# A change to a kernel

A Trainium2 kernel in raw Bass. Each change is traced through the code before it is run; then its result is given, and at the end why.

## The inputs

From the reference program:

~~~python
D_MODEL = 1024
BATCH = 1
SEQ = 1024
DEPTH = 1
HEAD_DIM = 64
N_HEADS_DIL = D_MODEL // (2 * HEAD_DIM)
N_HEADS_NA = D_MODEL // (2 * HEAD_DIM)
WIDTH_DIL = N_HEADS_DIL * HEAD_DIM
WIDTH_NA = N_HEADS_NA * HEAD_DIM
MIX_WIDTH = WIDTH_DIL + WIDTH_NA
DIL_PATTERNS = ((128, 1), (512, 4), (2048, 16))
DIL_BLOCK = 64
GRID_W = 64
NA_WIN_ROWS = 8
NA_WIN_COLS = 16
NA_Q_ROWS = 4
NA_Q_COLS = 16
NA_K_COLS = 32
N_GROUPS = 4
EXPERTS_PER_GROUP = 4
N_EXPERTS = N_GROUPS * EXPERTS_PER_GROUP
TOP_K_EXPERT = 2
D_EXPERT = 256
RMS_EPS = 1e-6
NEG_INF = -1e30
D_MIX = D_MODEL
EPS = 1e-6
GLA_HEADS = 4
GLA_DV_TOTAL = D_MIX // 2
GLA_DK_TOTAL = GLA_DV_TOTAL // 2
GLA_DK = GLA_DK_TOTAL // GLA_HEADS
GLA_DV = GLA_DV_TOTAL // GLA_HEADS
GLA_LOW_RANK = 16
GLA_GATE_NORM = 16.0
GLA_CHUNK = 64
S5_WIDTH = D_MIX // 4
S5_GROUP = 16
S5_GROUPS = S5_WIDTH // S5_GROUP
S5_STATE = 64
S5_DT_MIN = 1e-3
S5_DT_MAX = 1e-1
RG_WIDTH = D_MIX // 4
RG_HEADS = 4
RG_HEAD_DIM = RG_WIDTH // RG_HEADS
def setup_inputs(seed=0):
    out = dict(first_inputs(seed))
    for name, value in second_inputs(seed + 1).items():
        if name != "x":
            out[name + "_2"] = value
    return out
def setup_inputs(seed=0):
    import zlib
    import numpy as np
    out = dict(_drawn_inputs(seed))
    spreads = {}
    factors = {'b_group': 5.342,
     'b_router': 3.451,
     's5_lambda_re_2': 200.0,
     's5_lambda_im_2': 34.92,
     's5_log_dt_2': 30.344,
     's5_c_re_2': 21.416,
     's5_b_re_2': 8.0,
     's5_b_im_2': 8.0,
     's5_c_im_2': 8.0}
    for name, (base, spread) in spreads.items():
        noise = np.random.default_rng([zlib.crc32(name.encode()), seed]).standard_normal(out[name].shape)
        drawn = base * np.exp(spread * noise) if base else spread * noise
        out[name] = __import__('jax').numpy.asarray(drawn.astype(out[name].dtype))
    for name, factor in factors.items():
        out[name] = (out[name] * factor).astype(out[name].dtype)
    return out
~~~

## The kernel

This version passes the check below. Parts that the changes do not touch are left out, as marked.

~~~python
import concourse.bass as bass
from concourse import mybir
from contextlib import ExitStack
import numpy as np
P = 128
S = 1024
D = 1024
NT = D // P
HALF = 512
DH = 64
NH = 16
NEG = -1e30
EPS = 1e-6
SLOTS = 4
RING = 4
STRIP = 1920
NF, NI = 7 * P, 5 * P
N_EXP, N_GRP, EPG = 16, 4, 4
F_EXP = 256
NBLK = 2 * S // P + N_EXP - 1
# ... lines 21 to 29 left out
CH = 64
# ... lines 31 to 35 left out
for _name, _n in (("norm_mix", 8), ("g_out", 8), ("norm_ffn", 8), ("norm_final", 8), ("attn_norm", 8),
                  ("gk_bias", 2), ("gla_norm", 1), ("lam_re", 8), ("lam_im", 8), ("log_dt", 8), ("s5_d", 2),
# ... lines 38 to 42 left out
for _name, _n in (("ones", P), ("ident", P), ("causal", P), ("route", NT * 20), ("low", NT * 16), ("rg", 4 * P),
# ... lines 44 to 51 left out
def build(nc, xT, params, w_in, w_out, w_moe, w_in2, w_out2, w_up, w_down, dil_strip, na_strip, s5_b, s5_c, out):
    f32, i32, u32 = mybir.dt.float32, mybir.dt.int32, mybir.dt.uint32
    ALU, ACT, AX = mybir.AluOpType, mybir.ActivationFunctionType, mybir.AxisListType
    x_slots = nc.dram_tensor("x_slots", (NBLK * P, D), f32, kind="Internal").ap()
    y_slots = nc.dram_tensor("y_slots", (NBLK * P, D), f32, kind="Internal").ap()
    ctx = ExitStack()
    with ctx:
        def sb(name, shape, dt=f32):
            return ctx.enter_context(nc.sbuf_tensor(name, shape, dt))
        def sem(name):
            return ctx.enter_context(nc.semaphore(name))
        f32r = mybir.dt.float32r
        with ExitStack() as second:
            hTr = [second.enter_context(nc.sbuf_tensor(f"hT_part{t}", [P, S], f32r)) for t in range(NT)]
            Wr = [second.enter_context(nc.sbuf_tensor(f"work_part{t}", [P, S], f32r)) for t in range(37 + RING)]
        hT = sb("hT", [P, NT, S])
        W = sb("work", [P, 37, S])
        ring = sb("ring", [P, RING, NT * P])
# ... lines 70 to 81 left out
        PS = [ctx.enter_context(nc.psum_tensor(f"ps{i}", [P, S], f32)) for i in range(SLOTS)]
# ... lines 83 to 87 left out
        def par(name, c=0, n=1):
            return cst[:, PCOLS[name] + c:PCOLS[name] + c + n]
        def mat(name, c=0, n=P):
            return cst[:, MCOLS[name] + c:MCOLS[name] + c + n]
        ones, ident = mat("ones"), mat("ident")
        w_loaded = [sem(f"w_loaded{i}") for i in range(RING)]
        mm_done = sem("mm_done")
# ... lines 95 to 119 left out
        scores_ready, exp_done, pT_ready, heads_done, f_ready = (
            sem("scores_ready"), sem("exp_done"), sem("pT_ready"), sem("heads_done"), sem("f_ready"))
# ... lines 122 to 125 left out
        in2_ready = sem("in2_ready")
        qz_ready, onep_ready, s5v_ready, pool_link, s5c_ready = (sem(n) for n in ("qz_ready", "onep_ready", "s5v_ready", "pool_link", "s5c_ready"))
        conv_ready, gates_ready, tanh_ready, root_ready, ggate_ready, rg_ready = (
            sem("conv_ready"), sem("gates_ready"), sem("tanh_ready"), sem("root_ready"), sem("ggate_ready"), sem("rg_ready"))
        s5b_ready, s5bT_ready, s5x_ready, s5y_ready, s5g_ready, s5s_ready, s5_ready = (
            sem("s5b_ready"), sem("s5bT_ready"), sem("s5x_ready"), sem("s5y_ready"), sem("s5g_ready"), sem("s5s_ready"), sem("s5_ready"))
# ... lines 132 to 145 left out
        U_IN, U_OUT, U_IN2 = 0, 24, 32
        U_OUT2 = U_IN2 + 18
        U_UP = U_OUT2 + 8
        split_units = list(range(0, U_IN2)) + list(range(U_UP, len(units)))
        split_of = {u: n for n, u in enumerate(split_units)}
        at = [0]
        def take(k):
            at[0] += k
            return at[0] - k
# ... lines 155 to 157 left out
        def done(n):
            return n + 1 - sum((c["use"] < n) + (c["root_use"] < n) for c in norms)
        split_base = [0]
        xn_base = [0]
        def add_norm(src, gain, dst, scratch, tiles, use, root_use=None, parts=None):
            root_use = use + 1 if root_use is None else root_use
            norms.append(dict(src=src, gain=gain, dst=dst, scratch=scratch, tiles=tiles, use=use, sq0=sq_base[0],
# ... lines 165 to 174 left out
        Wp = [W[:, t, :] for t in range(29)]
# ... lines 176 to 179 left out
        for m in range(9):
            if m < 8:
                U_VT.append(take(1))
            if m >= 1:
                U_V.append(take(1))
        LAG_T, LAG_O = 2, 3
        NU = NH * NT
        LAG_F = 5
        use_s, use_t, use_o, use_f = {}, {}, {}, {}
        for t in range(NU + LAG_F):
            if t < NU:
                use_s[t] = take(1)
            if 0 <= t - LAG_T < NU:
                use_t[t - LAG_T] = take(1)
            if 0 <= t - LAG_O < NU:
                use_o[t - LAG_O] = take(1)
            if NU - NT <= t - LAG_F:
                use_f[t - LAG_F - (NU - NT)] = take(1)
        YHI, YLO = [Wr[t][:, :] for t in range(8)], [Wr[t][:, :] for t in (15, 8, 9, 10, 11, 12, 13, 14)]
        n_dil = add_norm(Wp[0:4], "g_out", Bp[0:4], Wp[16:19], 4, take(1), at[0] + 1, parts=(YHI[0:4], YLO[0:4]))
        n_na = add_norm(Wp[4:7] + [Wp[14]], "g_out", Bp[4:8], Wp[19:22], 4, take(1), at[0] + 1, parts=(YHI[4:8], YLO[4:8]))
        take(2)
        P_OUT = take(8)
        n_ffn = add_norm(Hp, "norm_ffn", Bp, Wp[19:22], 8, take(2))
        P_ROUTE = take(1)
        P_XTM = take(8)
        P_RANK = take(1)
        use_x, use_g, use_y, use_h = {}, {}, {}, {}
        for t in range(NBLK + 2):
            for lag, of in ((0, use_x), (1, use_g), (2, use_y), (1, use_h)):
                if 0 <= t - lag < NBLK:
                    of[t - lag] = take(1)
# ... lines 212 to 223 stand in the diff
                MAIN.append(take(1))
            if j >= 1:
                P_CX.append(take(1))
        MAIN += [take(1), take(1)]
        P_GLU = take(2)
        MAIN.append(take(1))
        n_rg = add_norm(Wp[2:4], "rg_norm", Wp[2:4], [Wp[19], Wp[20], Wp[23]], 2, take(1), at[0] + 3)
        n_s5 = add_norm(Wp[0:2], "s5_norm", Wp[0:2], [Wp[19], Wp[20], Wp[21]], 2, take(1), at[0] + 3)
        P_GK = take(2)
        take(2)
        MAIN += [take(1), take(1)]
        P_KLT = take(2)
        P_KV = take(8)
        P_SC = take(4)
        P_O, gla_sum, gla_root = {}, {}, {}
        for what, h in GLA_STEPS:
            {"o": P_O, "sum": gla_sum, "root": gla_root}[what][h] = take(1)
        n_gla = [add_norm([Wp[4 + h] if h < 2 else Wp[17 + h]], "gla_norm", [Bp[h]],
# ... lines 242 to 260 left out
        for u in range(NU):
            emptied[use_s[u]], emptied[use_t[u]], emptied[use_o[u]] = (scores_ready, u + 1), (pT_ready, u + 1), (heads_done, u + 1)
# ... lines 263 to 265 left out
        for b in range(NBLK):
            emptied[use_x[b]], emptied[use_g[b]] = (xT_ready, b + 1), (up_ready, b + 1)
            emptied[use_h[b]], emptied[use_y[b]] = (hT_ready, b + 1), (y_ready, b + 1)
        for m in range(8):
# ... lines 270 to 276 left out
            emptied[P_BU[m]] = emptied[P_BU[m] + 1] = (s5in_ready, m + 1)
            emptied[P_CX[m]] = (s5y_ready, m + 1)
        for m in range(19):
            emptied[MAIN[m]] = (in2_ready, m + 1)
        for m in range(2):
            emptied[P_S5T + m] = (s5bT_ready, m + 1)
# ... lines 283 to 285 left out
        for m in range(4):
            emptied[P_RG[m]] = (gates_ready, m + 1)
# ... lines 288 to 293 left out
        unit_use += MAIN[0:16] + MAIN[17:19]
# ... lines 295 to 298 left out
        PG_U, PG_RX, PG_RG, PG_Q, PG_K, PG_V, PG_G = 0, 2, 4, 6, 8, 10, 14
# ... lines 300 to 303 left out
        BT, YS = [Wp[27], Wp[28]], [Wp[4], Wp[5]]
# ... lines 305 to 307 left out
        RV = {"L": (0, 160), "gd": (160, 32), "oh": (192, 32), "gm": (224, 8), "gw": (232, 8), "v4": (240, 32),
              "o1": (272, 32), "o2": (304, 32), "m1": (336, 8), "m2": (344, 8), "d1": (352, 8), "w1": (360, 8),
              "w2": (368, 8), "t4": (376, 32), "v4b": (408, 32), "c4": (440, 32), "tm": (472, 8), "gs": (480, 8),
              "t5": (488, 32), "nblk": (520, 16), "ends": (536, 16), "start": (552, 16), "fe": (568, NBLK), "fq": (600, NBLK),
              "s1": (640, 128), "s2": (768, 128), "member": (896, 128), "p1": (1024, 8), "p2": (1032, 8),
              "p1i": (1040, 8), "p2i": (1048, 8), "wait_i": (1056, NBLK), "page_i": (1088, NBLK), "ends_i": (1120, 16),
              "tot": (1152, 128), "base": (1280, 144), "cmp": (1424, 16 * NBLK), "ntok": (1936, 16)}
# ... lines 315 to 327 left out
        def _(sp):
            def experts():
                for e in range(N_EXP):
                    if e == 0:
                        sp.wait_ge(mm_done, done(P_OUT + 7))
                        sp.wait_ge(heads_done, NU)
                    if e == 1:
                        sp.wait_ge(normed, n_ffn["index"] + 1)
                    if e == 2:
                        sp.wait_ge(mm_done, done(P_RANK - 1))
                    if e >= XBUF:
                        if e == XBUF:
                            sp.wait_ge(dispatch_ready, 1)
                        sp.wait_ge(blocks_done, sp.value_load(R("ends_i")[0:1, e - XBUF:e - XBUF + 1].bitcast(i32), min_val=1, max_val=NBLK + 1))
                    sp.dma_start(xw[:, (e % XBUF) * XPG * S:(e % XBUF + 1) * XPG * S], w_moe[e]).then_inc(expert_dma[e % XBUF], 16)
                    if e >= 1:
                        sp.wait_ge(expert_dma[(e - 1) % XBUF], 16 * ((e - 1) // XBUF + 1))
                        sp.sem_inc(expert_loaded, 1)
                sp.wait_ge(expert_dma[(N_EXP - 1) % XBUF], 16 * ((N_EXP - 1) // XBUF + 1))
                sp.sem_inc(expert_loaded, 1)
            for i in range(4):
                sp.dma_start(hT[:, 2 * i:2 * i + 2, :], xT[:, 2 * i:2 * i + 2, :]).then_inc(x_loaded[i], 16)
# ... lines 350 to 361 stand in the diff
                    sp.wait_ge(wlo_ready, split_of[u - RING] + 1)
                elif u >= RING:
                    sp.wait_ge(mm_done, done(unit_use[u - RING]))
                sp.dma_start(ring[:, u % RING, 0:src.shape[-1]], src).then_inc(w_loaded[u % RING], 16)
            for t in range(NT):
                sp.wait_ge(xn_ready, n_fin2["xn0"] + t + 1)
                sp.dma_start(out[:, t, :], hT[:, t, :]).then_inc(out_stored, 16)
            sp.wait_ge(out_stored, 16 * NT)
        STRIPS = [hT[:, 0:2, :].rearrange("p a b -> p (a b)")[:, 0:STRIP],
                  hT[:, 2:4, :].rearrange("p a b -> p (a b)")[:, 0:STRIP]]
        SB = [hT[:, 4, :], hT[:, 5, :], W[:, 24, :]]
        PT = [hT[:, 6, :], hT[:, 7, :]]
        @block.gpsimd
        def _(pool):
            pool.memset(epsc[:], EPS).then_inc(eps_set, 1)
            pool.memset(zeros[:], 0.0).then_inc(eps_set, 1)
            def split(n):
                u = split_units[n]
                cols = units[u].shape[-1]
                pool.wait_ge(w_loaded[u % RING], 16 * (u // RING + 1))
                if n >= 2:
                    pool.wait_ge(mm_done, done(unit_use[split_units[n - 2]]))
                w = ring[:, u % RING, 0:cols]
# ... lines 385 to 389 left out
            for h in range(NH):
# ... lines 391 to 411 left out
                if h >= 2:
                    pool.wait_ge(scores_ready, NT * (h - 1))
# ... lines 414 to 417 left out
            pool.wait_ge(slots_zeroed, 16 * NBLK)
            pool.wait_ge(mm_done, done(use_s[NU - 1]))
# ... lines 420 to 422 left out
            pool.wait_ge(heads_done, NU)
# ... lines 424 to 427 left out
            for tt in range(NT):
                pool.wait_ge(xtm_ready, tt + 1)
                for name in ("p1i", "p2i"):
                    pool.indirect_dma_start(x_slots, bass.IndirectOffsetOnAxis(ap=R(name)[:, tt:tt + 1].bitcast(u32), axis=0),
                                            Wp[tt], None, bounds_check=NBLK * P - 1, oob_is_err=True).then_inc(x_scattered, 16)
            pool.wait_ge(x_scattered, 16 * 2 * NT)
            for b in range(NBLK):
# ... lines 435 to 437 left out
            for i in range(3):
                pool.wait_ge(y_stored[i], 16 * ((NBLK - i + 2) // 3))
            pool.wait_ge(mm_done, done(use_y[NBLK - 1]))
            for tt in range(NT):
                for r, name in enumerate(("p1i", "p2i")):
# ... lines 443 to 445 left out
                    pool.indirect_dma_start(YG[k], None, y_slots, bass.IndirectOffsetOnAxis(ap=R(name)[:, tt:tt + 1].bitcast(u32), axis=0),
                                            bounds_check=NBLK * P - 1, oob_is_err=True).then_inc(y_gathered[k], 16)
# ... lines 448 to 451 left out
            def link(ins):
                links[0] += 1
                ins.then_inc(pool_link, 1)
                pool.wait_ge(pool_link, links[0])
# ... lines 456 to 470 left out
        def _(pe):
            def slot(n):
                if n >= SLOTS:
                    pe.wait_ge(*emptied[n - SLOTS])
                return PS[n % SLOTS]
            def unit(u):
                pe.wait_ge(w_loaded[u % RING], 16 * (u // RING + 1))
                return ring[:, u % RING, :]
            def column_tile(u, n, rhs, kt=NT):
                ps, w = slot(n), unit(u)
# ... lines 481 to 486 left out
            def first_pair(u, n0, n1, hi, ready, base, lo=None):
                pss = [slot(n0), slot(n1)]
# ... lines 489 to 493 left out
                last = len(hi) - 1
                for k in range(len(hi)):
                    pe.wait_ge(ready, base + k + 1)
                    w = slice(k * P, (k + 1) * P)
                    for i in range(2):
                        for half in range(2):
                            c = slice(half * HALF, (half + 1) * HALF)
                            mm = pe.matmul(pss[i][:, c], ws[i][0][:, w], hi[k][:, c], start=(k == 0), stop=(lo is None and k == last))
                            if lo is not None:
                                pe.matmul(pss[i][:, c], ws[i][0][:, w], lo[k][:, c], start=False, stop=False)
                                mm = pe.matmul(pss[i][:, c], ws[i][1][:, w], hi[k][:, c], start=False, stop=(k == last))
                        if k == last:
                            mm.then_inc(mm_done, 1)
            def parts_tile(u, n, hi, lo, ready=None, base=0):
                ps, s = slot(n), split_of[u]
# ... lines 509 to 520 left out
            def token_tile(u, n, lhs):
                ps, w = slot(n), unit(u)
# ... lines 523 to 527 left out
            def norm_sum(c):
                ps = slot(c["use"])
# ... lines 530 to 536 left out
            def norm_root(c):
                pe.wait_ge(inverse_ready, c["index"] + 1)
                ps = slot(c["root_use"])
# ... lines 540 to 552 left out
            for m in range(9):
                if m < 8:
                    parts_tile(U_IN + 16 + m, U_VT[m], *n_mix["parts"])
                if m >= 1:
                    pe.wait_ge(vT_ready, m)
                    ps = slot(U_V[m - 1])
                    for tt in range(NT):
                        mm = pe.transpose(ps[:, tt * P:(tt + 1) * P], Wp[24][:, tt * P:(tt + 1) * P], ident)
                    mm.then_inc(mm_done, 1)
            def scores(u):
                h, i = u // NT, u % NT
                k0, k1 = key_tiles(h, i)
                ps = slot(use_s[u])
# ... lines 566 to 574 left out
            def turn(u):
                k0, k1 = key_tiles(u // NT, u % NT)
                pe.wait_ge(exp_done, u + 1)
                ps = slot(use_t[u])
                for j in range(k1 - k0):
                    mm = pe.transpose(ps[:, j * P:(j + 1) * P], SB[u % 3][:, j * P:(j + 1) * P], ident)
                mm.then_inc(mm_done, 1)
            def mix(u):
# ... lines 583 to 585 left out
                ps = slot(use_o[u])
# ... lines 587 to 590 left out
            def turn_out(i):
                pe.wait_ge(heads_done, NU - NT + i + 1)
                ps = slot(use_f[i])
                for k in range(NT):
                    mm = pe.transpose(ps[:, k * P:(k + 1) * P], Bp[i][:, k * P:(k + 1) * P], ident)
                mm.then_inc(mm_done, 1)
            pe.wait_ge(qkv_ready, 24)
            for t in range(NU + LAG_F):
                if t < NU:
                    scores(t)
                if 0 <= t - LAG_T < NU:
                    turn(t - LAG_T)
                if 0 <= t - LAG_O < NU:
                    mix(t - LAG_O)
                if NU - NT <= t - LAG_F:
                    turn_out(t - LAG_F - (NU - NT))
# ... lines 607 to 610 left out
            first_pair(U_OUT, P_OUT, P_OUT + 1, YHI, xlo_ready, n_dil["lo0"], YLO)
            for m in range(2, 8):
                parts_tile(U_OUT + m, P_OUT + m, YHI, YLO)
            norm(n_ffn)
            pe.wait_ge(normed, n_ffn["index"] + 1)
            ps = slot(P_ROUTE)
# ... lines 617 to 621 left out
            for tt in range(NT):
                ps = slot(P_XTM + tt)
                for k in range(NT):
                    mm = pe.transpose(ps[:, k * P:(k + 1) * P], Bp[k][:, tt * P:(tt + 1) * P], ident)
                mm.then_inc(mm_done, 1)
            pe.wait_ge(member_ready, 1)
            ps = slot(P_RANK)
# ... lines 629 to 632 left out
            def block_x(b):
                pe.wait_ge(block_loaded[b % 2], 16 * (b // 2 + 1))
                ps = slot(use_x[b])
                for k in range(NT):
                    mm = pe.transpose(ps[:, k * P:(k + 1) * P], XB[b % 2][:, k * P:(k + 1) * P], ident)
                mm.then_inc(mm_done, 1)
            def block_g(b):
# ... lines 640 to 642 left out
                ps = slot(use_g[b])
# ... lines 644 to 647 left out
            def block_h(b):
                pe.wait_ge(up_ready, b + 1)
                ps = slot(use_h[b])
                for f in range(2):
                    mm = pe.transpose(ps[:, f * P:(f + 1) * P], HA[b % 2][:, f * P:(f + 1) * P], ident)
                mm.then_inc(mm_done, 1)
            def block_y(b):
                pe.wait_ge(hT_ready, b + 1)
                ps = slot(use_y[b])
# ... lines 657 to 661 left out
            for t in range(NBLK + 2):
                for lag, stage in ((0, block_x), (1, block_g), (2, block_y), (1, block_h)):
                    if 0 <= t - lag < NBLK:
                        stage(t - lag)
            for tt in range(NT):
                pe.wait_ge(ysum_added, tt + 1)
                ps = slot(P_YSUM + tt)
                for k in range(NT):
                    mm = pe.transpose(ps[:, k * P:(k + 1) * P], YG[(2 * tt + 1) % 4][:, k * P:(k + 1) * P], ident)
                mm.then_inc(mm_done, 1)
            norm(n_fin1)
            norm(n_att2)
            main = [0]
            def project(count=1):
                for _ in range(count):
                    m = main[0]
                    main[0] += 1
                    if m < 14:
                        column_tile(U_IN2 + m, MAIN[m], Bp)
                    elif m != 16:
                        token_tile(U_IN2 + m - (m > 16), MAIN[m], Bp)
                    else:
                        ps = slot(MAIN[m])
                        for half in range(2):
                            for k in range(NT):
                                mm = pe.matmul(ps[0:16, half * HALF:(half + 1) * HALF], mat("low", k * 16, 16),
                                               Bp[k][:, half * HALF:(half + 1) * HALF], start=(k == 0), stop=(k == NT - 1))
# ... lines 689 to 701 stand in the diff
                    ps = slot(P_RG[2 * c + gate])
                    for half in range(2):
# ... lines 704 to 710 stand in the diff
                    pe.wait_ge(in2_ready, 4)
                    for c in range(2):
                        ps = slot(P_BU[j] + c)
                        for half in range(2):
                            mm = pe.matmul(ps[:, half * HALF:(half + 1) * HALF], BT[c][:, j * P:(j + 1) * P],
                                           Wp[PG_U + j // 4][:, half * HALF:(half + 1) * HALF], start=True, stop=True)
                        mm.then_inc(mm_done, 1)
                if j < 8:
                    project()
                if j >= 1:
                    i = j - 1
                    pe.wait_ge(s5x_ready, i + 1)
                    pe.wait_ge(s5c_ready, 1)
                    r = 32 * (i % 4)
                    ps = slot(P_CX[i])
                    for half in range(2):
                        for c, x in enumerate((VR[i % 2], VI[i % 2])):
                            mm = pe.matmul(ps[r:r + 32, half * HALF:(half + 1) * HALF], cmat[:, c, i, :],
                                           x[:, half * HALF:(half + 1) * HALF], start=(c == 0), stop=(c == 1))
                    mm.then_inc(mm_done, 1)
            project(2)
            pe.wait_ge(s5g_ready, 2)
            for m in range(2):
                ps = slot(P_GLU + m)
# ... lines 735 to 739 left out
            project(1)
            norm_sum(n_rg)
            norm_sum(n_s5)
            pe.wait_ge(in2_ready, 17)
            for m in range(2):
                ps = slot(P_GK + m)
# ... lines 746 to 751 left out
            project(2)
            pe.wait_ge(gprods, 1)
            for m in range(2):
                ps = slot(P_KLT + m)
                for tt in range(NT):
                    mm = pe.transpose(ps[:, tt * P:(tt + 1) * P], Wp[PG_K + m][:, tt * P:(tt + 1) * P], ident)
                mm.then_inc(mm_done, 1)
            vv = W[:, PG_V:PG_V + 4, :].rearrange("p a (b c) -> p (a b) c", c=HALF)
            for m in range(2):
                pe.wait_ge(klT_ready, m + 1)
                for q4 in range(4):
                    ps = slot(P_KV + 4 * m + q4)
# ... lines 764 to 770 left out
            for h in range(4):
                m, r0 = h // 2, (h % 2) * DH
                ps = slot(P_SC + h)
# ... lines 774 to 778 left out
            pe.wait_ge(in2_ready, 19)
            pe.wait_ge(state_ready, 8)
            for what, h in GLA_STEPS:
# ... lines 782 to 789 left out
                ps = slot(P_O[h])
# ... lines 791 to 821 left out
        def _(act):
            links = [0]
            def link(ins):
                links[0] += 1
                ins.then_inc(act_link, 1)
                act.wait_ge(act_link, links[0])
# ... lines 828 to 834 left out
            def norm_std(c):
# ... lines 836 to 838 left out
                act.activation(std[:, c["index"] % 4, :], PS[c["use"] % SLOTS][:, 0:NT], ACT.Sqrt, bias=epsc[:],
# ... lines 840 to 843 left out
            def norm_parts(c):
                for t in range(c["tiles"]):
                    act.wait_ge(xn_ready, c["xn0"] + t + 1)
                    act.activation(c["parts"][0][t], c["dst"][t], ACT.Copy).then_inc(xhi_ready, 1)
# ... lines 848 to 854 left out
            for m in range(24):
                if m >= 16:
# ... lines 857 to 859 left out
                    act.activation(Wp[24], PS[U_VT[m - 16] % SLOTS][:, :], ACT.Copy).then_inc(vT_ready, 1)
                n = U_QKV[m] if m < 16 else U_V[m - 16]
                act.wait_ge(mm_done, done(n))
                ps = PS[n % SLOTS]
# ... lines 864 to 868 left out
                act.activation(dst, src, ACT.Copy, scale=DH ** -0.5 if m < 8 else 1.0).then_inc(qkv_ready, 1)
            def expo(u):
                k0, k1 = key_tiles(u // NT, u % NT)
                act.wait_ge(scores_ready, u + 1)
# ... lines 873 to 875 left out
            def copy_pT(u):
# ... lines 877 to 881 left out
                act.activation(PT[u % 2][:, 0:(k1 - k0) * P], PS[n % SLOTS][:, 0:(k1 - k0) * P], ACT.Copy).then_inc(pT_ready, 1)
            def copy_f(i):
                act.wait_ge(mm_done, done(use_f[i]))
                ps = PS[use_f[i] % SLOTS]
                act.activation(W[:, 0:7, i * P:(i + 1) * P], ps[:, 0:7 * P].rearrange("p (k n) -> p k n", n=P), ACT.Copy)
                act.activation(Wp[14][:, i * P:(i + 1) * P], ps[:, 7 * P:8 * P], ACT.Copy).then_inc(f_ready, 1)
            for t in range(NU + LAG_F):
                if t < NU:
                    expo(t)
                if 0 <= t - LAG_T < NU:
                    copy_pT(t - LAG_T)
                if NU - NT <= t - LAG_F:
                    copy_f(t - LAG_F - (NU - NT))
# ... lines 895 to 907 left out
            for tt in range(NT):
                act.wait_ge(mm_done, done(P_XTM + tt))
                act.activation(Wp[tt], PS[(P_XTM + tt) % SLOTS][:, :], ACT.Copy).then_inc(xtm_ready, 1)
            act.wait_ge(x_scattered, 16 * 2 * NT)
            def block_xT(b):
# ... lines 913 to 915 left out
                act.activation(XT[b % 2], PS[use_x[b] % SLOTS][:, :], ACT.Copy).then_inc(xT_ready, 1)
            def block_silu(b):
# ... lines 918 to 920 left out
                act.activation(SG[b % 2], PS[use_g[b] % SLOTS][:, 0:F_EXP], ACT.Silu).then_inc(silu_ready, 1)
# ... lines 922 to 924 left out
            for t in range(NBLK + 3):
                for lag, stage in ((0, block_xT), (1, block_silu), (3, block_store)):
                    if 0 <= t - lag < NBLK:
# ... lines 928 to 932 left out
                act.wait_ge(xn_ready, n_fin1["xn0"] + t + 1)
            norm(n_att2, fin1_gate)
            act.wait_ge(normed, n_att2["index"] + 1)
            dsts = [Wp[PG_RX], Wp[PG_RX + 1], Wp[PG_U], Wp[PG_U + 1], Wp[PG_RG], Wp[PG_RG + 1], Wp[PG_Q], Wp[PG_Q + 1],
                    Wp[PG_K], Wp[PG_K + 1]] + [Wp[PG_G + j] for j in range(4)]
            vdst = W[:, PG_V:PG_V + 4, :].rearrange("p a (b c) -> p (a b) c", c=HALF)
            main = [0]
            def take_out(count=1):
                for _ in range(count):
                    m = main[0]
                    main[0] += 1
                    act.wait_ge(mm_done, done(MAIN[m]))
                    ps = PS[MAIN[m] % SLOTS]
                    if m < 14:
                        dst, src = dsts[m], ps[:, :]
                    elif m != 16:
                        v = m - 14 - (m > 16)
                        dst, src = vdst[:, :, v * P:(v + 1) * P], ps[:, :].rearrange("p (a b) -> p a b", a=NT)
                    else:
# ... lines 952 to 961 stand in the diff
                    act.wait_ge(mm_done, done(n))
                    act.activation(Wp[(23 if gate else 21) + c], PS[n % SLOTS][:, :], ACT.Sigmoid,
# ... lines 964 to 976 stand in the diff
                act.activation(Wp[c], YS[c], ACT.Gelu_apprx_tanh).then_inc(s5g_ready, 1)
            act.wait_ge(s5x_ready, 8)
            act.wait_ge(mm_done, done(P_CX[7]))
            take_out(2)
            for c in range(2):
                n = P_GLU + c
                act.wait_ge(mm_done, done(n))
                act.activation(Wp[22 - c], PS[n % SLOTS][:, :], ACT.Sigmoid, bias=par("b_glu", c)).then_inc(s5s_ready, 1)
            def rg_gate(t):
                act.wait_ge(rg_ready, 2)
            norm_squares(n_rg, rg_gate)
            take_out(1)
            def s5_gate(t):
                act.wait_ge(s5_ready, 2)
            norm_squares(n_s5, s5_gate)
            norm_std(n_rg)
            norm_std(n_s5)
            act.wait_ge(gk_abs, 2)
            link(act.activation(pair(27), pair(27), ACT.Exp, scale=-1.0))
            act.activation(pair(27), pair(27), ACT.Ln, bias=1.0).then_inc(gk_ln, 1)
            act.wait_ge(bc_ready, 1)
            for k in range(4):
# ... lines 999 to 1003 left out
                if k in (0, 2):
                    take_out(1)
            for m in range(2):
                last = act.activation(decay[:, m, :], Wp[25 + m].rearrange("p (n c) -> p n c", c=CH)[:, :, CH - 1], ACT.Exp)
            last.then_inc(decay_ready, 1)
            for m in range(2):
                n = P_KLT + m
                act.wait_ge(mm_done, done(n))
                act.activation(Wp[21 + m], PS[n % SLOTS][:, :], ACT.Copy).then_inc(klT_ready, 1)
            for h in range(4):
                act.activation(Wp[PG_G + h], Wp[PG_G + h], ACT.Silu).then_inc(gsilu, 1)
            for h in range(5):
                if h < 4:
# ... lines 1017 to 1019 left out
                    act.activation(n_gla[h]["src"][0], PS[P_O[h] % SLOTS][:, :], ACT.Copy).then_inc(o_ready, 1)
# ... lines 1021 to 1028 left out
            for j in range(FF):
# ... lines 1030 to 1033 left out
                act.activation(Wp[22 + j % 3], PS[n % SLOTS][:, :], ACT.Identity, bias=par("ff_cb", j),
                               scale=par("ff_w", 2 * FF + j)).then_inc(conv0_ready, 1)
                act.wait_ge(conv1_ready, j + 1)
                act.activation(Wp[22 + j % 3], Wp[22 + j % 3], ACT.Gelu_apprx_tanh).then_inc(gelu_ready, 1)
# ... lines 1038 to 1040 left out
                act.activation(FHI[j % FF_KEEP], Wp[22 + j % 3], ACT.Copy).then_inc(ffhi_ready, 1)
# ... lines 1042 to 1045 left out
        def _(dve):
            links = [0]
            def link(ins):
                links[0] += 1
                ins.then_inc(dve_link, 1)
                dve.wait_ge(dve_link, links[0])
            def norm_inverse(c):
# ... lines 1053 to 1055 left out
                dve.tensor_tensor(c["scratch"][2].rearrange("p (t n) -> p t n", n=P), r.unsqueeze(2).to_broadcast([P, NT, P]),
                                  ident.unsqueeze(1).to_broadcast([P, NT, P]), ALU.mult).then_inc(inverse_ready, 1)
            def norm_apply(c):
                r = PS[c["root_use"] % SLOTS][:, :]
                dve.wait_ge(root_spread, c["index"] + 1)
                for t in range(c["tiles"] + (1 if c["parts"] else 0)):
                    if t < c["tiles"]:
                        g = par(c["gain"], t + (4 if c is n_na else 0))
# ... lines 1064 to 1102 left out
            def exp_parts(x, w):
                k, r, p, t, ki = (tmp()[:, 0:w] for _ in range(5))
# ... lines 1105 to 1123 left out
            lre, lim = par("lam_re", 0, 8), par("lam_im", 0, 8)
            dt, a, b = tmp(), tmp(), tmp()
            two_k, part = exp_parts(par("log_dt", 0, 8), 8)
# ... lines 1127 to 1152 left out
            cm1, cosb, sinb, ere, eim, t1, l2, fre, fim = (tmp() for _ in range(9))
# ... lines 1154 to 1183 left out
            lam = par("rg_lam", 0, 2)
            na_, mx_, z, z2 = (tmp()[:, 0:2] for _ in range(4))
# ... lines 1186 to 1202 left out
            def biased(u):
# ... lines 1204 to 1222 left out
                scores = PS[n % SLOTS][:, 0:nk] if w == nk else PS[n % SLOTS][:, :].rearrange("p (b w) -> p b w", w=HALF)[:, :, 0:w]
                dve.tensor_tensor_reduce(out=banks(SB[u % 3][:, 0:nk]), in0=scores, in1=banks(bias), scale=-1.0,
                                         scalar=3.0e38, op0=ALU.add, op1=ALU.min,
                                         accum_out=negm[:, u % 4:u % 4 + 1]).then_inc(scores_ready, 1)
            def head_out(u):
# ... lines 1228 to 1232 left out
                dve.tensor_scalar(Bp[i][:, h * DH:(h + 1) * DH], PS[use_o[u] % SLOTS][:, 0:DH], rd, None, ALU.mult).then_inc(heads_done, 1)
            for t in range(NU + LAG_O + 1):
                if t < NU:
                    biased(t)
                if 0 <= t - LAG_O - 1 < NU:
# ... lines 1238 to 1242 left out
            def add_to_h(n0, base):
                for m in range(8):
                    dve.wait_ge(mm_done, done(n0 + m))
                    dve.tensor_tensor(Hp[m], PS[(n0 + m) % SLOTS][:, :], Hp[m], ALU.add).then_inc(h_ready, 1)
# ... lines 1247 to 1255 left out
            link(dve.tensor_tensor(v3("L", 20), PS[P_ROUTE % SLOTS][:, 0:160].rearrange("p (t n) -> p t n", n=20),
# ... lines 1257 to 1277 left out
            for g in range(N_GRP):
                sel = v3("oh", 4)[:, :, g:g + 1].to_broadcast([P, NT, 4])
                dve.tensor_tensor(v3("s1", 16)[:, :, 4 * g:4 * g + 4], v3("o1", 4), sel, ALU.mult)
                last = dve.tensor_tensor(v3("s2", 16)[:, :, 4 * g:4 * g + 4], v3("o2", 4), sel, ALU.mult)
            link(last)
# ... lines 1283 to 1293 left out
            rank = PS[P_RANK % SLOTS][:, 0:P].rearrange("p (t e) -> p t e", e=16)
            link(dve.tensor_copy(R("tot"), PS[P_RANK % SLOTS][:, HALF:HALF + P]))
# ... lines 1296 to 1313 left out
            tt_(cmp3, R("ends").unsqueeze(1).to_broadcast([P, NBLK, 16]),
                mat("blk", 0, NBLK).unsqueeze(2).to_broadcast([P, NBLK, 16]), ALU.is_le)
# ... lines 1316 to 1329 left out
            def block_up(b):
# ... lines 1331 to 1333 left out
                dve.tensor_tensor(HA[b % 2], PS[use_g[b] % SLOTS][:, F_EXP:2 * F_EXP], SG[b % 2], ALU.mult).then_inc(up_ready, 1)
            def block_hT(b):
# ... lines 1336 to 1338 left out
                dve.tensor_copy(HAT[b % 2], PS[use_h[b] % SLOTS][:, 0:F_EXP]).then_inc(hT_ready, 1)
            def block_y(b):
# ... lines 1341 to 1344 left out
                dve.tensor_copy(YB[b % 3], PS[use_y[b] % SLOTS][:, :]).then_inc(y_ready, 1)
            for t in range(1, NBLK + 2):
                for lag, stage in ((1, block_up), (2, block_y), (1, block_hT)):
                    if 0 <= t - lag < NBLK:
                        stage(t - lag)
            for tt in range(NT):
# ... lines 1351 to 1359 left out
                dve.tensor_tensor(cols, PS[(P_YSUM + tt) % SLOTS][:, :].rearrange("p (k n) -> p k n", n=P), cols,
# ... lines 1361 to 1365 left out
            for j in range(8):
                cols = slice(j * P, (j + 1) * P)
                dve.tensor_scalar(br[0][:, cols], bm[0][:, cols], s5p[:, 4, j:j + 1], None, ALU.mult)
                last = dve.tensor_scalar(br[1][:, cols], bm[1][:, cols], s5p[:, 25, j:j + 1], None, ALU.mult)
            link(last)
            for j in range(8):
# ... lines 1372 to 1375 left out
                last = dve.scalar_tensor_tensor(out=bm[1][:, cols], in0=bm[1][:, cols], scalar=fr, in1=br[0][:, cols],
                                                op0=ALU.mult, op1=ALU.add)
            last.then_inc(s5b_ready, 1)
            dve.tensor_scalar(Wp[18][:, 256:512], Wp[18][:, 256:512], -1.0, None, ALU.mult).then_inc(s5c_ready, 1)
            for c in range(2):
                x, y = Wp[PG_RX + c], Wp[19 + c]
                dve.wait_ge(in2_ready, c + 1)
                link(dve.tensor_scalar(y, x, par("rg_w", 6 + c), par("rg_cb", c), ALU.mult, ALU.add))
                for s_ in range(1, 4):
                    ins = dve.scalar_tensor_tensor(out=y[:, s_:S], in0=x[:, 0:S - s_], scalar=par("rg_w", 2 * (3 - s_) + c),
                                                   in1=y[:, s_:S], op0=ALU.mult, op1=ALU.add)
                    if s_ < 3:
                        link(ins)
                    else:
                        ins.then_inc(conv_ready, 1)
            dve.wait_ge(conv_ready, 2)
            for c in range(2):
                xc, th, ix, rc = Wp[19 + c], Wp[21 + c], Wp[23 + c], Wp[25 + c]
                dve.wait_ge(tanh_ready, c + 1)
                dve.tensor_scalar(rc, th, 1.0, None, ALU.add).then_inc(onep_ready, 1)
                dve.wait_ge(onep_ready, c + 1)
                link(dve.reciprocal(rc, rc))
                link(dve.tensor_tensor(ix, ix, xc, ALU.mult))
                link(dve.tensor_scalar(xc, rc, 2.0, -1.0, ALU.mult, ALU.add))
                dve.wait_ge(root_ready, c + 1)
# ... lines 1401 to 1413 stand in the diff
                dve.tensor_tensor(YS[j // 4][r, :], PS[P_CX[j] % SLOTS][r, :], YS[j // 4][r, :], ALU.add).then_inc(s5y_ready, 1)
            for j in range(8):
                rr = s5p[:, 0, j:j + 1]
                ec, es, vr, vi = EC[j % 2], ES[j % 2], VR[j % 2], VI[j % 2]
                if j >= 2:
                    dve.wait_ge(s5x_ready, j - 1)
                dve.memset(ec[:, 0:1], 1.0)
                link(dve.memset(es[:, 0:1], 0.0))
                for k2 in range(10):
                    n = 1 << k2
                    wc, ws = s5p[:, 5 + 2 * k2, j:j + 1], s5p[:, 6 + 2 * k2, j:j + 1]
                    dve.tensor_scalar(TA[:, 0:n], es[:, 0:n], ws, None, ALU.mult)
                    link(dve.tensor_scalar(TB[:, 0:n], ec[:, 0:n], ws, None, ALU.mult))
                    dve.scalar_tensor_tensor(out=ec[:, n:2 * n], in0=ec[:, 0:n], scalar=wc, in1=TA[:, 0:n],
                                             op0=ALU.mult, op1=ALU.subtract)
                    link(dve.scalar_tensor_tensor(out=es[:, n:2 * n], in0=es[:, 0:n], scalar=wc, in1=TB[:, 0:n],
                                                  op0=ALU.mult, op1=ALU.add))
                dve.wait_ge(mm_done, done(P_BU[j] + 1))
                if j >= 2:
                    dve.wait_ge(mm_done, done(P_CX[j - 2]))
                bre, bim = PS[P_BU[j] % SLOTS][:, :], PS[(P_BU[j] + 1) % SLOTS][:, :]
                dve.tensor_tensor(vr, bre, ec, ALU.mult)
                dve.tensor_tensor(TA, bim, es, ALU.mult)
                dve.tensor_tensor(vi, bim, ec, ALU.mult)
                dve.tensor_tensor(TB, bre, es, ALU.mult).then_inc(s5in_ready, 1)
                dve.wait_ge(s5in_ready, j + 1)
                dve.tensor_tensor(vr, vr, TA, ALU.add)
# ... lines 1441 to 1447 stand in the diff
            for c in range(2):
                dve.tensor_tensor(Wp[c], Wp[c], Wp[22 - c], ALU.mult).then_inc(s5_ready, 1)
            norm_inverse(n_rg)
            norm_inverse(n_s5)
            norm_apply(n_rg)
            norm_apply(n_s5)
            bcp, ex = pair(25), pair(27)
            for m in range(2):
                n = P_GK + m
                dve.wait_ge(mm_done, done(n))
                x = PS[n % SLOTS][:, :]
                dve.tensor_scalar(Wp[25 + m], x, par("gk_bias", m), None, ALU.add).then_inc(gk_biased, 1)
                dve.wait_ge(gk_biased, m + 1)
                dve.scalar_tensor_tensor(out=Wp[27 + m], in0=Wp[25 + m], scalar=-1.0, in1=Wp[25 + m], op0=ALU.mult, op1=ALU.max).then_inc(gk_abs, 1)
                link(dve.tensor_scalar(Wp[25 + m], Wp[25 + m], 0.0, 1.0 / 16, ALU.min, ALU.mult))
            link(dve.memset(Wp[4], 1.0))
            link(dve.memset(Wp[4].rearrange("p (n c) -> p n c", c=CH)[:, :, 0:1], 0.0))
            dve.wait_ge(gk_ln, 1)
            link(dve.scalar_tensor_tensor(out=bcp, in0=ex, scalar=-1.0 / 16, in1=bcp, op0=ALU.mult, op1=ALU.add))
            for m in range(2):
                last = dve.tensor_tensor_scan(Wp[25 + m], Wp[4], Wp[25 + m], 0.0, ALU.mult, ALU.add)
            link(last)
# ... lines 1470 to 1489 left out
            for m in range(2):
                for q4 in range(4):
                    n_ = P_KV + 4 * m + q4
                    dve.wait_ge(mm_done, done(n_))
                    for j in range(4):
# ... lines 1495 to 1497 left out
                        for hh in range(2):
                            r = slice(hh * DH, (hh + 1) * DH)
                            c0 = (j % 2) * HALF + (j // 2) * 256 + hh * P
                            kv = PS[n_ % SLOTS][r, c0:c0 + P]
                            if n == 0:
                                last = dve.tensor_copy(st[m][r, 1, :], kv)
                            else:
                                last = dve.scalar_tensor_tensor(out=st[m][r, n + 1, :], in0=st[m][r, n, :],
                                                                scalar=decay[r, m, n:n + 1], in1=kv,
                                                                op0=ALU.mult, op1=ALU.add)
                        if j < 3 and n < NCH - 2:
                            link(last)
                    last.then_inc(state_ready, 1)
                    dve.wait_ge(state_ready, 4 * m + q4 + 1)
            causal = mat("causal").bitcast(i32)
            for h in range(4):
# ... lines 1514 to 1518 left out
                for tt_ in range(NT):
                    cols = slice(tt_ * P, (tt_ + 1) * P)
                    last = dve.copy_predicated(Mp[h][:, cols], causal, PS[n % SLOTS][:, cols])
                last.then_inc(intra_ready, 1)
# ... lines 1523 to 1529 left out
            for what, i in FFN_STEPS:
# ... lines 1531 to 1534 left out
                y, x = Wp[22 + j % 3], PS[n % SLOTS]
                dve.wait_ge(conv0_ready, j + 1)
                link(dve.scalar_tensor_tensor(out=y[:, 1:S], in0=x[:, 0:S - 1], scalar=par("ff_w", FF + j), in1=y[:, 1:S],
                                              op0=ALU.mult, op1=ALU.add))
                dve.scalar_tensor_tensor(out=y[:, 2:S], in0=x[:, 0:S - 2], scalar=par("ff_w", j), in1=y[:, 2:S],
# ... lines 1540 to 1542 left out
                dve.tensor_tensor(y, PS[(n + 1) % SLOTS][:, :], y, ALU.mult).then_inc(prod_ready, 1)
# ... lines 1544 to 1569 left out
def pack(i):
# ... lines 1571 to 1588 left out
    put("s5_d", tiles(i["s5_d_2"][0]))
# ... lines 1590 to 1602 left out
    put("ident", np.eye(P), MCOLS)
# ... lines 1604 to 1619 left out
    put("blk", np.broadcast_to(np.arange(NBLK)[None], (P, NBLK)), MCOLS)
# ... lines 1621 to 1646 left out
def kernel(**inputs):
# ... lines 1648 to 1651 left out
    args = [nc.dram_tensor(k, a.shape, mybir.dt.from_np(a.dtype), kind="ExternalInput").ap() for k, a in arrays.items()]
    args.append(nc.dram_tensor("outT", (P, NT, S), mybir.dt.float32, kind="ExternalOutput").ap())
# ... lines 1654 to 1657 left out
~~~

## The check

Each version is built for the chip and then run in the instruction-level simulator with its race detector on. The run must end, and the outputs must be finite and agree with the reference within bounds. A version can fail by a data race, a semaphore race, a deadlock, NaN or inf, wrong values, a read of memory that it has not written, or a refusal by the build. The simulator fills memory that was never written with NaN and refuses most reads of bytes that still belong to an earlier tile. The race detector takes semaphore waits and drains, with what follows from them, as order. Queue order serves between TensorE's matmuls and transposes, except in the row-tile case below; on another engine it does not order a compute instruction's write after an earlier compute instruction's read, whatever the distance. It also counts as data races, when nothing orders them, two engines on one PSUM bank and 32-partition quadrant, reads included; two matmuls from different row tiles of one tiling mode into one bank and quadrant; and two Pool instructions in which different Q7 cores both read or both write the same 16 partitions, the cores being counted from each operand's start partition. A wait on an engine's compute instruction covers its earlier compute instructions. Most reads of SBUF or PSUM bytes last written under another tensor's name are refused, padding included.

## Change 1, to the kernel above

~~~diff
--- before.py
+++ after.py
@@ -212,12 +212,12 @@
         P_YSUM = take(8)
         n_fin1 = add_norm(Hp, "norm_final", Hp, Wp[22:25], 8, take(2))
         n_att2 = add_norm(Hp, "attn_norm", Bp, Wp[22:25], 8, take(2))
-        MAIN = [take(1) for _ in range(4)]
+        MAIN = [take(1) for _ in range(3)]
+        P_RG = [take(1) for _ in range(4)]
+        MAIN.append(take(1))
         P_S5T = take(2)
-        P_RG, P_BU, P_CX = [], [], []
-        for c in range(2):
-            P_RG += [take(1), take(1)]
-            MAIN.append(take(1))
+        MAIN += [take(1), take(1)]
+        P_BU, P_CX = [], []
         for j in range(9):
             if j < 8:
                 P_BU.append(take(2))
@@ -350,12 +350,11 @@
                 if i == 0:
                     sp.dma_start(cst[:], params).then_inc(cst_loaded, 16)
             for u, src in enumerate(units):
-                if u == U_OUT:
+                if u == U_OUT + 2:
                     sp.wait_ge(zero_set, 1)
                     for b in range(NBLK):
+                        sp.wait_ge(scores_ready, NU // (NBLK + 1) * (b + 1))
                         sp.dma_start(x_slots[b * P:(b + 1) * P, :].rearrange("p (k n) -> p k n", n=P), ZERO.unsqueeze(1).to_broadcast([P, NT, P])).then_inc(slots_zeroed, 16)
-                if u == U_IN2 + RING:
-                    experts()
                 if u == U_OUT + 2:
                     sp.wait_ge(mm_done, done(use_s[NU - 1]))
                 if u >= RING and u - RING in split_of:
@@ -689,13 +688,7 @@
                         mm.then_inc(mm_done, 1)
             first_pair(U_IN2, MAIN[0], MAIN[1], Bp, xn_ready, n_att2["xn0"])
             main[0] = 2
-            project(2)
-            pe.wait_ge(s5b_ready, 1)
-            for c in range(2):
-                ps = slot(P_S5T + c)
-                for j in range(8):
-                    mm = pe.transpose(ps[:, j * P:(j + 1) * P], Wp[10 + c][:, j * P:(j + 1) * P], ident)
-                mm.then_inc(mm_done, 1)
+            project(1)
             for c in range(2):
                 pe.wait_ge(conv_ready, c + 1)
                 for gate in range(2):
@@ -704,7 +697,14 @@
                         mm = pe.matmul(ps[:, half * HALF:(half + 1) * HALF], mat("rg", (2 * gate + c) * P),
                                        Wp[19 + c][:, half * HALF:(half + 1) * HALF], start=True, stop=True)
                     mm.then_inc(mm_done, 1)
-                project(1)
+            project(1)
+            pe.wait_ge(s5b_ready, 1)
+            for c in range(2):
+                ps = slot(P_S5T + c)
+                for j in range(8):
+                    mm = pe.transpose(ps[:, j * P:(j + 1) * P], Wp[10 + c][:, j * P:(j + 1) * P], ident)
+                mm.then_inc(mm_done, 1)
+            project(2)
             pe.wait_ge(s5bT_ready, 2)
             for j in range(9):
                 if j < 8:
@@ -952,10 +952,7 @@
                         act.wait_ge(s5g_ready, 2)
                         dst, src = Wp[5][0:16, :], ps[0:16, :]
                     act.activation(dst, src, ACT.Copy, scale=DH ** -0.5 if m in (6, 7) else 1.0).then_inc(in2_ready, 1)
-            take_out(4)
-            for c in range(2):
-                act.wait_ge(mm_done, done(P_S5T + c))
-                act.activation(BT[c], PS[(P_S5T + c) % SLOTS][:, :], ACT.Copy).then_inc(s5bT_ready, 1)
+            take_out(3)
             for c in range(2):
                 for gate in range(2):
                     n = P_RG[2 * c + gate]
@@ -964,13 +961,20 @@
                                    bias=par("rg_bx" if gate else "rg_ba", c)).then_inc(gates_ready, 1)
                 act.wait_ge(gates_ready, 2 * c + 2)
                 act.activation(Wp[21 + c], Wp[21 + c], ACT.Tanh, scale=sp4[:, c:c + 1]).then_inc(tanh_ready, 1)
-                take_out(1)
-            for c in range(2):
-                act.wait_ge(in2_ready, 6)
-                act.activation(Wp[PG_RG + c], Wp[PG_RG + c], ACT.Gelu_apprx_tanh).then_inc(ggate_ready, 1)
-            for c in range(2):
+            def rg_root(c):
                 act.wait_ge(onep_ready, c + 1)
                 act.activation(Wp[21 + c], Wp[21 + c], ACT.Sqrt, scale=4.0).then_inc(root_ready, 1)
+            rg_root(0)
+            take_out(1)
+            for c in range(2):
+                act.wait_ge(mm_done, done(P_S5T + c))
+                act.activation(BT[c], PS[(P_S5T + c) % SLOTS][:, :], ACT.Copy).then_inc(s5bT_ready, 1)
+            take_out(1)
+            rg_root(1)
+            take_out(1)
+            act.wait_ge(in2_ready, 6)
+            for c in range(2):
+                act.activation(Wp[PG_RG + c], Wp[PG_RG + c], ACT.Gelu_apprx_tanh).then_inc(ggate_ready, 1)
             take_out(8)
             act.wait_ge(s5y_ready, 8)
             for c in range(2):
@@ -1401,13 +1405,15 @@
                 link(dve.tensor_tensor(rc, rc, th, ALU.mult))
                 link(dve.tensor_tensor(ix, ix, rc, ALU.mult))
                 link(dve.tensor_tensor_scan(Wp[PG_RX + c], xc, ix, 0.0, ALU.mult, ALU.add))
-                dve.wait_ge(ggate_ready, c + 1)
-                dve.tensor_tensor(Wp[PG_RX + c], Wp[PG_RX + c], Wp[PG_RG + c], ALU.mult).then_inc(rg_ready, 1)
             dve.wait_ge(in2_ready, 4)
-            dve.wait_ge(rg_ready, 2)
-            for c in range(2):
-                last = dve.tensor_scalar(YS[c], Wp[PG_U + c], par("s5_d", c), None, ALU.mult)
-            link(last)
+            def rg_out():
+                for c in range(2):
+                    dve.wait_ge(ggate_ready, c + 1)
+                    dve.tensor_tensor(Wp[PG_RX + c], Wp[PG_RX + c], Wp[PG_RG + c], ALU.mult).then_inc(rg_ready, 1)
+                dve.wait_ge(rg_ready, 2)
+                for c in range(2):
+                    last = dve.tensor_scalar(YS[c], Wp[PG_U + c], par("s5_d", c), None, ALU.mult)
+                link(last)
             def s5_out(j):
                 r = slice(32 * (j % 4), 32 * (j % 4) + 32)
                 dve.wait_ge(mm_done, done(P_CX[j]))
@@ -1441,7 +1447,9 @@
                 link(dve.tensor_tensor(vi, vi, TB, ALU.subtract))
                 dve.tensor_tensor_scan(vr, rr.to_broadcast([P, S]), vr, 0.0, ALU.mult, ALU.add)
                 dve.tensor_tensor_scan(vi, rr.to_broadcast([P, S]), vi, 0.0, ALU.mult, ALU.add).then_inc(s5v_ready, 1)
-                if j >= 1:
+                if j == 0:
+                    rg_out()
+                else:
                     s5_out(j - 1)
             s5_out(7)
             dve.wait_ge(s5s_ready, 2)
~~~

### Trace

**Step 1. Hunks in order.**
- Use numbering: `MAIN` starts with 3 uses instead of 4. Four `P_RG` uses follow, then one `MAIN`, two `P_S5T`, two `MAIN`. This moves PSUM slots (`n % 4`) in the second mixer's head.
- SP queue: the zeroing of `x_slots` moves from `u == U_OUT` to `u == U_OUT + 2`, with a wait on `scores_ready` before each block. The lines `if u == U_IN2 + RING:` and `experts()` go.
- PE: the `s5b_ready` wait and the `P_S5T` transposes move behind the four gate matmuls. The `project` calls are regrouped.
- PE, inside the gate loop: `project(1)` leaves it, and `project(1)`, the transposes and `project(2)` follow.
- ACT: `take_out(4)` becomes `take_out(3)`, and the `BT` copies leave this place.
- ACT: `rg_root` is a function, interleaved with `take_out(1)` and the `BT` copies. Gelu of `PG_RG` comes last.
- DVE: the `ggate_ready` product and the `YS` initialisation go into `rg_out`.
- DVE: `rg_out()` runs at `j == 0`, `s5_out(j - 1)` otherwise.

**Step 2. Use order against PE issue order.**
With base B: `MAIN[0..2]` = B..B+2, `P_RG` = B+3..B+6, `MAIN[3]` = B+7, `P_S5T` = B+8, B+9, `MAIN[4]`, `MAIN[5]` = B+10, B+11. PE runs `first_pair` (B, B+1), `project(1)` (B+2), four gates, `project(1)` (B+7), two transposes, `project(2)`. The orders are equal, so `done(n)` still counts the intended `mm_done` increments. The total of uses before `P_BU` is 12 on both sides: old 4+2+3+3.

**Step 3. Do the slot waits close a cycle?**
The gate at B+4 waits for `emptied[B]`, `in2_ready >= 1`. B+6 waits for `MAIN[2]`, `in2_ready >= 3`, which `take_out(3)` gives before any gate. B+7 waits for `P_RG[0]`, B+8 for `P_RG[1]`, B+9 for `P_RG[2]`, and B+10 for `P_RG[3]`, all from ACT's sigmoids, which wait only on gates already issued. B+11 waits for `MAIN[3]`. ACT takes that after `rg_root(0)`, whose `onep_ready >= 1` DVE gives after `tanh_ready >= 1`. No cycle is present.

**Step 4. ACT and DVE handshakes.**
`rg_root(1)` waits for `onep_ready >= 2`. DVE reaches it in trip c = 1 after `root_ready >= 1` in trip 0 (already sent by `rg_root(0)`) and `tanh_ready >= 2` (sent before both roots). DVE trip 1 then needs `root_ready >= 2`, which follows `take_out(1)`, the `BT` copies and another `take_out(1)`. The copies need PE transposes, which need `s5b_ready`, and DVE sets that before the conv. DVE then waits for `in2_ready >= 4`, met by then.

`rg_out` at j = 0 waits for `ggate_ready`, sent after `in2_ready >= 6`, with no dependence on DVE's S5 loop. `take_out(8)` comes after the Gelus, so it does not hold them back. PE at j = 1 waits for `s5x_ready >= 1`, for which DVE's `s5v_ready` at j = 0 is already issued before `rg_out`. This part can progress.

**Step 5. `YS` over `PG_RG`.**
`YS = [Wp[4], Wp[5]]` and `PG_RG = 4`, the same bytes. In `rg_out` both products read `PG_RG`, then `dve.wait_ge(rg_ready, 2)` orders the `YS` writes after them, and `link(last)` orders these before `s5_out(0)` at j = 1. ACT's in-place Gelu is covered by `ggate_ready`. The aliasing holds. The places of `EC`, `ES`, `VR`, `VI`, `TA`, `TB` are partly in left out lines. The final scan of `PG_RX` is linked, so every preceding DVE access is complete before j = 0 either way.

**Step 6. The zeroing's new waits.**
`NBLK` = 16 + 15 = 31, `NU` = 128, `NU // 32` = 4. The waits are `scores_ready` 4, 8, ..., 124, all at most 128, so all are reachable. Could SP holding back units 26 and up starve the attention? `V` uses units 16 to 23, and the scores use no ring unit. Units 24 and 25 are issued before the stall. Pool needs `slots_zeroed` at 16 * 31 only behind its head loop, whose printed wait is on `scores_ready`. It closes: `scores_ready` grows without Pool's later part, and the old wait on `done(use_s[NU - 1])` already sat at the same `u`. Where `ZERO` lives is in left out lines.

**Step 7. The removed `experts()` call.**
Is it called anywhere else? The SP body is printed whole apart from the diff: `def experts()`, the `xT` loads, the `params` load, the unit loop, and the `out` stores. Old lines 350 to 361 are exactly the hunk's twelve lines, so nothing hides there. The only call was `experts()` under `u == U_IN2 + RING`, and no call was added. The function is defined and never run.

What it provided: `sp.dma_start(xw[...], w_moe[e]).then_inc(expert_dma[e % XBUF], 16)` for 16 experts, and 16 increments of `expert_loaded`. In the printed code no other writer of `xw` from `w_moe` exists, and no other increment of `expert_loaded`.

**Step 8. Who needs it?**
`block_g(b)` on PE has left out lines 640 to 642 before `ps = slot(use_g[b])`. The table name `wait_i` with `NBLK` entries beside `page_i` points to a per-block expert count read into a wait, but the wait itself is not printed. The purpose of `sp.sem_inc(expert_loaded, 1)` after each full expert load is to release such a wait; its value would be at least 1 for block 0, while the semaphore stays at 0.

With that wait, PE stops in trip t = 1 of the block loop. Then `mm_done` stays below `done(use_g[0])`, so ACT's silu and DVE's `block_up(0)` never run, `y_ready` stays 0, and Pool stays at its block stores and gathers. SP, past unit 35, reaches u = 36 and waits on `done(unit_use[32])`, which lies behind the blocks. All engines stop. If the wait were absent, PE would instead read `xw` bytes that no expert load wrote, a read of unloaded memory.

**Step 9. Does anything fail earlier?**
The reordered gate and S5 code of steps 2 to 5 comes after the expert blocks, and the run never reaches it. Before the blocks only the zeroing changed, and its waits are met. The `experts()` gates on `heads_done`, `normed` and `dispatch_ready` were waits of SP only; with their DMAs gone nothing remains to order.

**Step 10. Weighing.**
The regrouped head of the second mixer looks consistent in uses, slots and semaphores. The lost `experts()` call is certain on every schedule: the expert weights are never loaded and `expert_loaded` never rises. The likeliest first symptom is PE waiting for ever in `block_g(0)`, with the others behind it. An uninitialised read of `xw` is the lesser alternative, should the left out lines hold no such wait. The forecast is a hang.

Verdict before the run: it deadlocks (chance of passing: 3 in 100).

### Result

The version deadlocked.

~~~text
DeadlockException: Deadlock detected!
simulate(): machine quiescent with 9 timeline(s) still parked — deadlock:
  Core 0: PE is stuck at I-6405 (EventSemaphore, just before kernel.py:644): expert_loaded (Sem120) is 0 and must be >= 1. Nothing found on this core adds to it.
  Core 0: DVE is stuck at I-18262 (TensorTensor, kernel.py:1338): silu_ready (Sem169) is 0 and must be >= 1. ACT I-15883 (Activation, kernel.py:921) would add 1, but ACT is stuck at it; 30 more instructions would add to it.
  Core 0: PL is stuck at I-811 (DMACopy, kernel.py:436): mm_done (Sem104) is 444 and must be >= 447. PE I-6461 (Matmult, kernel.py:644) would add 1, but comes 16 instructions after I-6405, where PE is stuck; 284 more instructions would add to it.
  Core 0: SP is stuck at I-190 (DMACopy, kernel.py:364): mm_done (Sem104) is 444 and must be >= 575. PE I-6461 (Matmult, kernel.py:644) would add 1, but comes 16 instructions after I-6405, where PE is stuck; 284 more instructions would add to it.
  Core 0: ACT is stuck at I-15883 (Activation, kernel.py:921): mm_done (Sem104) is 444 and must be >= 445. PE I-6461 (Matmult, kernel.py:644) would add 1, but comes 16 instructions after I-6405, where PE is stuck; 284 more instructions would add to it.
~~~

## Trying a fix

Steps 7 and 8 found this: PE's `expert_loaded` is 0, needs 1, and nothing adds to it. SP's 575 is a ring wait behind the blocks. The repair must supply the call `experts()` before unit `U_IN2 + RING`. Five of nine parked timelines are printed.

~~~diff
--- before.py
+++ after.py
@@ -358,4 +358,6 @@
                 if u == U_OUT + 2:
                     sp.wait_ge(mm_done, done(use_s[NU - 1]))
+                if u == U_IN2 + RING:
+                    experts()
                 if u >= RING and u - RING in split_of:
                     sp.wait_ge(wlo_ready, split_of[u - RING] + 1)
~~~

At `u == U_IN2 + RING` SP again loads all 16 experts and raises `expert_loaded` before its ring waits reach past the blocks. The zeroing stays at `U_OUT + 2`. The new risk is the regrouped mixer head, which now runs for the first time: `EC`, `ES` and `TA` are written before `rg_out`, and their places are not printed. Uses and semaphores recount cleanly, so a pass is expected. Chance of passing: 88 in 100.

The patched version passed the check.

The run passes, which bears out the forecast; the patched version was not run on a chip. The patch cures the fault: the 16 loads and the increments of `expert_loaded` are back, at the unit where they stood before the change. It gives up only the deletion of the call; the moved zeroing and the regrouped mixer head stay. The head ran only as part of the whole version, so its hunks are not proven singly.

## Why change 1 failed

The rule comes from the code and the message: a wait whose only increments were removed never ends. Before the change, SP made the call at `u == U_IN2 + RING`, ahead of that unit's wait on a use behind the expert blocks. A chip would hang too; the Trainium skill's page on debugging hangs names unsatisfiable semaphore waits as a cause (not run).

The trace in hindsight. The forecast of a hang was right, and step 7 decided it.

Step 8 is false in "Pool stays at its block stores and gathers": `block_store` is an ACT stage, and Pool is parked at a DMACopy in its block loop, ahead of the gathers. That copy is likely the load of a later block.

Step 8 inferred PE's wait, since the lines of `block_g` that would hold it are left out; the message confirms it and drops the alternative of reading unloaded `xw`. The patched version keeps the moved zeroing and the regrouped gate code, which supports steps 2 to 6 for this check. Steps 5 and 6 left the places of `ZERO` and the S5 scratch open.

To carry over. When an edit moves or deletes code, look for calls that are lost, list the semaphores that each one incremented, and check that every wait on them can still reach its count.
